# Sliding-window and gated linear attention block followed by a gated feed-forward network

A Trainium2 kernel in raw Bass, and a series of changes to it. Each change is traced through the code, then its result is given.

The kernel runs a prologue, then four token blocks of a mixer with sliding-window attention and gated linear attention, then a gated feed-forward stage over two halves of the tokens. Weight units stream through a ring of three `stage` slots and are split into high and low float32r parts, so that each product with them is three TensorE matmuls. TensorE accumulates into the PSUM buffers `dense` and `aux`; ScalarE and VectorE evacuate them, GpSimd takes small row statistics, and the SP queue moves weights, activations and the intermediate `h_mid`. Each engine has its own program, and counting semaphores such as `dense_done`, `w_lo_ready` and `res_added` order one engine's accesses against another's.

## The inputs

The reference program's inputs, by name, type and shape:

~~~text
x: float32 [1, 2048, 1024]
meta_tokens: float32 [16, 1024]
norm1_w: float32 [1, 1024]
w_in: float32 [1, 1024, 2320]
gla_gate_w2: float32 [1, 16, 256]
gla_gate_b: float32 [1, 256]
gla_norm_w: float32 [1, 128]
swa_sinks: float32 [1, 8]
w_out: float32 [1, 1024, 1024]
norm2_w: float32 [1, 1024]
w_gate: float32 [1, 1024, 2816]
w_up: float32 [1, 1024, 2816]
w_down: float32 [1, 2816, 1024]
final_norm_w: float32 [1024]
~~~

## The kernel

This version passes the check below. Parts that the changes do not touch are left out, as marked.

~~~python
from contextlib import ExitStack
import concourse.bass as bass
from concourse import mybir
F32 = mybir.dt.float32
F32R = mybir.dt.float32r
BF16 = mybir.dt.bfloat16
ALU = mybir.AluOpType
ACT = mybir.ActivationFunctionType
AX_X = mybir.AxisListType.X
P = 128
D = 1024
KT_N = D // P
CH = 64
META = 16
DH = 64
KEYS = CH + META + P
PREV = CH + META
QH = 8
GH = 4
DK = 64
DV = 128
BT = 4
BLK = BT * P
BLOCKS = 4
SUPER = 2
F_TILES = 22
GROUPS = F_TILES // 2
HALF = 512
UNIT = 1024
RING = 3
RANK = 16
EPS = 1e-6
SV, GK, GLR = 0, 128, 384
NARROW = 400
U_NARROW, U_Q, U_K, U_GQ, U_GV, U_GG, U_OUT = 0, 4, 8, 9, 11, 15, 19
UNITS = 27
FFN_UNITS = 6 * GROUPS
C_ID, C_TRI, C_CHUNK, CONSTS = 0, 128, 256, 258
M_ROW, M_MASK, M_MASK0, MASKS = 0, 128, 336, 544
def quarter(b, u, c):
    return 4 * (UNITS * b + u) + c + 1
def build(nc, x, meta, n1w, n2w, fw, w_block, w_ffn, w2b, gw, sinks, consts, masks, h_mid, out):
    with ExitStack() as outer:
        def alloc(stack, name, shape, dt=F32):
            return stack.enter_context(nc.sbuf_tensor(name, shape, dt))
        def sem(name):
            return outer.enter_context(nc.semaphore(name))
# ... lines 48 to 55 left out
        dense = outer.enter_context(nc.psum_tensor("dense", [P, 4, HALF], F32))
        aux = outer.enter_context(nc.psum_tensor("aux", [P, 4, HALF], F32))
        ident = cst[:, C_ID:C_ID + P]
        tri = cst[:, C_TRI:C_TRI + P]
        c_in = sem("c_in")
        def wait_alone(eng, *waits):
            for _, value in waits:
                eng.compute_val(value)
            eng.wait_ge(c_in, 16 * 7)
            for signal, value in waits:
                eng.wait_ge(signal, value)
        w_loaded = [sem(f"w_loaded{i}") for i in range(RING)]
        w_hi_ready = sem("w_hi_ready")
        w_lo_ready = sem("w_lo_ready")
        dense_done = sem("dense_done")
        ffn_done = sem("ffn_done")
        def load_unit(sp, slot, src):
            sp.dma_start(stage[slot][:], src).then_inc(w_loaded[slot], 16)
# ... lines 74 to 76 left out
        def split_lo(dve, n, slot):
            dve.wait_ge(w_hi_ready, n + 1)
            nc.vector.tensor_tensor(w_lo[slot][:], stage[slot][:], w_hi[slot][:].bitcast(F32),
                                    ALU.subtract).then_inc(w_lo_ready, 1)
        def three_pass(out_ap, a_hi, a_lo, b_hi, b_lo, first, last):
            nc.tensor.matmul(out_ap, a_hi, b_lo, start=first, stop=False)
            nc.tensor.matmul(out_ap, a_lo, b_hi, start=False, stop=False)
            return nc.tensor.matmul(out_ap, a_hi, b_hi, start=False, stop=last)
# ... lines 85 to 110 left out
        gwb = alloc(mixer, "gwb", [P, DV])
        def load_x(eng, b):
            eng.dma_start(xn[:], x[b]).then_inc(x_in, 16)
        def norm1_squares(act, b):
            act.wait_ge(x_in, 16 * (b + 1))
            for t in range(BT):
                act.wait_ge(ss1_ready, BT * b + t)
                nc.scalar.activation(junk[:], xn[:, t, :], ACT.Square,
                                     accum_out=ss1[:, t:t + 1]).then_inc(ss1_ready, 1)
        def norm1_rstd(pool, b):
            pool.wait_ge(ms1_ready, b + 1)
            nc.gpsimd.tensor_tensor(rstd1[:], ms1[:], neg_half[:, 0:BT], ALU.pow).then_inc(rstd1_ready, 1)
        def norm1_mean(dve, b):
            dve.wait_ge(ss1_ready, BT * b + BT)
            nc.vector.tensor_scalar(ms1[:], ss1[:], 1.0 / D, EPS, ALU.mult, ALU.add).then_inc(ms1_ready, 1)
        def norm1_scale(dve, b):
            dve.wait_ge(rstd1_ready, b + 1)
            for t in range(BT):
                nc.vector.tensor_scalar(xn[:, t, :], xn[:, t, :], rstd1[:, t:t + 1], None,
                                        ALU.mult).then_inc(xn_ready, 1)
        def norm1_transpose(pe, b, k):
            for t in range(BT):
                last = nc.tensor.transpose(aux[:, k % 4, t * P:(t + 1) * P], xn[:, t, k * P:(k + 1) * P], ident)
            last.then_inc(xt_ready, 1)
        def norm1_hi(act, b, k):
            act.wait_ge(xt_ready, KT_N * b + k + 1)
            nc.scalar.activation(hn_hi[:, k, :], aux[:, k % 4, :], ACT.Copy,
                                 scale=n1[:, k:k + 1]).then_inc(xt_hi, 1)
        def norm1_lo(dve, b, k):
            dve.wait_ge(xt_hi, KT_N * b + k + 1)
            nc.vector.scalar_tensor_tensor(out=hn_lo[:, k, :], in0=aux[:, k % 4, :], scalar=n1[:, k:k + 1],
                                           in1=hn_hi[:, k, :].bitcast(F32), op0=ALU.mult,
                                           op1=ALU.subtract).then_inc(xt_lo, 1)
        with ExitStack() as st:
            WK, WN, WV = 0, 1, 5
# ... lines 146 to 163 left out
            with nc.Block() as block:
                @block.sync
                def _(sp):
                    sp.dma_start(mx[:], meta).then_inc(m_in, 16)
                    for dst, src in ((cst, consts), (masks_in, masks), (n1, n1w), (n2, n2w), (w2, w2b), (gwb, gw), (sinki, sinks)):
                        sp.dma_start(dst[:], src).then_inc(c_in, 16)
                    sp.dma_start(wm[:, WK, :], w_block[U_K]).then_inc(mw_in, 16)
                    for i in range(4):
                        sp.dma_start(wm[:, WN + i, :], w_block[U_NARROW + i]).then_inc(mw_in, 16)
                    for i in range(4):
                        sp.dma_start(wm[:, WV + i, :], w_block[U_GV + i]).then_inc(mw_in, 16)
                    load_x(sp, 0)
                    for u in range(RING):
                        load_unit(sp, u, w_block[u])
                @block.scalar
                def _(act):
                    nc.scalar.preload_act_table_set("natural_log_exp_and_others")
                    act.wait_ge(m_in, 16)
                    nc.scalar.activation(junk[0:META, :], mx[:], ACT.Square, accum_out=mss[:]).then_inc(m_act, 1)
                    act.wait_ge(m_pe, 4)
                    nc.scalar.activation(ga[:], aux[0:META, 1, 0:GH * DK], ACT.Abs).then_inc(m_act, 1)
                    act.wait_ge(m_act, 2)
                    nc.scalar.activation(gb[:], ga[:], ACT.Exp, scale=-1.0).then_inc(m_act, 1)
                    act.wait_ge(m_act, 3)
                    nc.scalar.activation(ga[:], gb[:], ACT.Ln, bias=1.0).then_inc(m_act, 1)
                    act.wait_ge(m_pe, 5)
                    nc.scalar.activation(ga[:], aux[0:META, 2, 0:GH * DK], ACT.Exp).then_inc(m_act, 1)
                    norm1_squares(act, 0)
                    for k in range(KT_N):
                        norm1_hi(act, 0, k)
                    for u in range(RING):
                        split_hi(act, u, u, 0)
                @block.gpsimd
                def _(pool):
                    nc.gpsimd.memset(neg_half[:], -0.5).then_inc(m_pool, 1)
                    pool.wait_ge(m_act, 1)
                    nc.gpsimd.tensor_scalar(mms[:], mss[:], 1.0 / D, EPS, ALU.mult, ALU.add).then_inc(m_pool, 1)
                    pool.wait_ge(m_pool, 2)
                    nc.gpsimd.tensor_tensor(mrs[:], mms[:], neg_half[0:META, 0:1], ALU.pow).then_inc(m_pool, 1)
                    norm1_rstd(pool, 0)
                @block.vector
                def _(dve):
                    nc.vector.memset(mg[:], 1.0)
                    nc.vector.memset(keys[:, BT, 0:CH], 0.0)
                    nc.vector.memset(v_prev[0:CH, BT, :], 0.0).then_inc(m_dve, 1)
                    dve.wait_ge(c_in, 16 * 7)
                    nc.vector.tensor_copy(row_ind[:], masks_in[:, M_ROW:M_ROW + P])
                    nc.vector.tensor_copy(mask[:, 0, :], masks_in[:, M_MASK0:M_MASK0 + KEYS])
                    nc.vector.tensor_copy(mask[:, 1, :], masks_in[:, M_MASK:M_MASK + KEYS])
                    nc.vector.tensor_copy(sinkb[:].rearrange("p (s g j) -> p s g j", s=2, g=2),
                                          sinki[:].rearrange("p (g s j) -> p s g j", s=2, g=2)).then_inc(m_dve, 1)
                    dve.wait_ge(m_dve, 2)
                    nc.vector.tensor_scalar(nsink[:], sinkb[:], -1.0, None, ALU.mult).then_inc(m_dve, 1)
                    dve.wait_ge(m_pool, 3)
                    nc.vector.tensor_scalar(mx[:], mx[:], mrs[:], None, ALU.mult).then_inc(m_dve, 1)
                    dve.wait_ge(m_pe, 1)
                    nc.vector.tensor_tensor(mt[:], aux[:, 0, 0:KT_N * META].rearrange("p (k m) -> p k m", k=KT_N),
                                            n1[:].unsqueeze(2).to_broadcast([P, KT_N, META]),
                                            ALU.mult).then_inc(m_dve, 1)
                    dve.wait_ge(m_pe, 2)
                    for t in range(BT + 1):
                        nc.vector.tensor_copy(keys[:, t, CH:PREV], aux[:, 1, 0:META])
                        nc.vector.tensor_copy(v_prev[CH:PREV, t, :], aux[0:META, 2, SV:SV + P])
                    nc.vector.tensor_copy(mn[:], aux[0:META, 2, 0:NARROW])
                    nc.vector.tensor_copy(mv[:], aux[0:META, 3, :]).then_inc(m_dve, 1)
                    dve.wait_ge(m_pe, 3)
                    nc.vector.tensor_copy(mg[0:RANK, :], aux[0:RANK, 0, 0:META]).then_inc(m_dve, 1)
                    dve.wait_ge(m_act, 4)
                    nc.vector.scalar_tensor_tensor(out=gb[:], in0=aux[0:META, 1, 0:GH * DK], scalar=0.0,
                                                   in1=ga[:], op0=ALU.min, op1=ALU.subtract).then_inc(m_dve, 1)
                    dve.wait_ge(m_act, 5)
                    nc.vector.tensor_tensor(gb[:], mn[:, GK:GK + GH * DK], ga[:], ALU.mult).then_inc(m_dve, 1)
                    dve.wait_ge(m_pe, 6)
                    nc.vector.tensor_copy(state[:, 2 * BT - 1, :, :],
                                          aux[:, 3, 0:2 * DV].rearrange("p (a v) -> p a v", a=2)).then_inc(m_dve, 1)
                    norm1_mean(dve, 0)
                    norm1_scale(dve, 0)
                    for k in range(KT_N):
                        norm1_lo(dve, 0, k)
                    for u in range(RING):
                        split_lo(dve, u, u)
                @block.tensor
                def _(pe):
                    pe.wait_ge(c_in, 16 * 7)
                    pe.wait_ge(m_dve, 4)
                    for k in range(KT_N):
                        last = nc.tensor.transpose(aux[:, 0, k * META:(k + 1) * META], mx[:, k * P:(k + 1) * P],
                                                   ident[0:META, 0:META])
                    last.then_inc(m_pe, 1)
                    pe.wait_ge(m_dve, 5)
                    pe.wait_ge(mw_in, 16 * 9)
# ... lines 255 to 261 left out
                    for k in range(KT_N):
                        last = nc.tensor.matmul(aux[0:META, 3, :], mt[:, k, :],
                                                wm[:, WV + k // 2, (k % 2) * HALF:(k % 2 + 1) * HALF],
                                                start=k == 0, stop=k == KT_N - 1)
                    last.then_inc(m_pe, 1)
                    pe.wait_ge(m_dve, 6)
                    nc.tensor.transpose(aux[0:RANK, 0, 0:META], mn[:, GLR:GLR + RANK],
# ... lines 269 to 275 left out
                    for h in range(GH):
                        last = nc.tensor.matmul(aux[(h % 2) * DK:(h % 2 + 1) * DK, 3, (h // 2) * DV:(h // 2 + 1) * DV],
                                                gb[:, h * DK:(h + 1) * DK], mv[:, h * DV:(h + 1) * DV],
                                                start=True, stop=True)
                    last.then_inc(m_pe, 1)
                    pe.wait_ge(m_dve, 10)
                    pe.wait_ge(xn_ready, BT)
# ... lines 283 to 342 left out
        denom_ready = sem("denom_ready")
        pt_prev_out = sem("pt_prev_out")
        swa_out = sem("swa_out")
        state_ready = sem("state_ready")
        o_out_dve = sem("o_out_dve")
        gss_ready = sem("gss_ready")
        gms_ready = sem("gms_ready")
        gla_scaled = sem("gla_scaled")
        gla_out = sem("gla_out")
        silu_step = sem("silu_step")
        gg_out = sem("gg_out")
        mt_lo = sem("mt_lo")
        res_added = sem("res_added")
        grs_ready = sem("grs_ready")
        sgw_ready = sem("sgw_ready")
        def next_unit(b, u, last):
            v = u + RING
            if v < UNITS:
                return w_block[v]
            return w_ffn[v - UNITS] if last else w_block[v - UNITS]
        def p1_retire_load(sp, b, u, last):
            sp.wait_ge(w_lo_ready, UNITS * b + u + 1)
            load_unit(sp, u % RING, next_unit(b, u, last))
        def p1_retire_hi(act, b, u):
            act.wait_ge(dense_done, quarter(b, u, 3))
            split_hi(act, UNITS * b + u + RING, u % RING, (UNITS // RING) * b + u // RING + 1)
        def p1_retire_lo(dve, b, u):
            split_lo(dve, UNITS * b + u + RING, u % RING)
        def load_xr(sp, b, half):
            sp.wait_ge(h_stored, 16 * (2 * b + half))
            sp.dma_start(xr[:], x[b][:, :, half * HALF:(half + 1) * HALF]).then_inc(xr_in, 16)
        def store_h(sp, b, half):
            sp.wait_ge(res_added, 8 * b + 4 * half + 4)
            sp.dma_start(h_mid[2 * b + half], xr[:].rearrange("p t n -> p (t n)")).then_inc(h_stored, 16)
        def sp_block(sp, b, last):
            for u in range(UNITS):
                p1_retire_load(sp, b, u, last)
                if u == 5:
                    load_xr(sp, b, 0)
                if u == U_K and not last:
                    sp.wait_ge(xt_ready, KT_N * b + KT_N)
                    load_x(sp, b + 1)
                if u == UNITS - 2:
                    store_h(sp, b, 0)
                    load_xr(sp, b, 1)
            store_h(sp, b, 1)
        def pe_block(pe, b, last):
            def unit(u):
                pe.wait_ge(w_lo_ready, UNITS * b + u + 1)
            def feature_quarter(u, bank, c):
                s = u % RING
                for k in (2 * c, 2 * c + 1):
                    w = slice(k * P, (k + 1) * P)
# ... lines 396 to 398 left out
            def token_quarter(u, q, t, a_hi, a_lo, cols):
                s = u % RING
                for i in range(2):
                    k = 2 * q + i
                    w = slice(i * HALF, i * HALF + cols)
                    ins = three_pass(dense[:, t, 0:cols], a_hi[:, k, t * P:(t + 1) * P],
                                     a_lo[:, k, t * P:(t + 1) * P], w_hi[s][:, w], w_lo[s][:, w],
                                     k == 0, k == KT_N - 1)
                ins.then_inc(dense_done, 1)
            for q in range(4):
                unit(U_NARROW + q)
                pe.wait_ge(xt_lo, KT_N * b + 2 * q + 2)
                for t in range(BT):
                    if q == 0 and t == 0:
                        pe.wait_ge(res_added, 2 * BT * b)
                    token_quarter(U_NARROW + q, q, t, hn_hi, hn_lo, NARROW)
            def rank_transposes():
                pe.wait_ge(narrow_out, BT * b + BT)
                for t in range(BT):
                    ins = nc.tensor.transpose(aux[0:RANK, 0, t * P:(t + 1) * P],
                                              narrow[:, t, GLR:GLR + RANK], ident)
                ins.then_inc(rank_ready, 1)
# ... lines 421 to 436 left out
            for j in range(5):
                unit(U_Q + j)
                if j < 4:
                    pe.wait_ge(narrow_out, BT * b + j + 1)
                else:
                    pe.wait_ge(q_out, 4 * b + 1)
# ... lines 443 to 450 left out
            def scores(s):
                t, hs = divmod(s, 2)
                if s == 0:
                    pe.wait_ge(q_out, 4 * b + 4)
                    pe.wait_ge(k_out, b + 1)
                    pe.wait_ge(decay_exp, 2 * b + 2)
                else:
# ... lines 458 to 555 left out
            def mix_transposes(k):
# ... lines 557 to 566 left out
                ins.then_inc(mt_ready, 1)
            def out_unit(half, q):
                u = U_OUT + 4 * half + q
                unit(u)
                pe.wait_ge(mt_lo, KT_N * b + 2 * q + 2)
                for t in range(BT):
                    if q == 0 and half == 0:
                        pe.wait_ge(gg_out, BT * b + t + 1)
                    if q == 0 and half == 1:
                        pe.wait_ge(res_added, 8 * b + t + 1)
                    token_quarter(u, q, t, mix_hi, mix_lo, HALF)
            def next_norm(k0):
# ... lines 579 to 600 left out
            out_unit(1, 3)
        def act_block(act, b, last):
            def retire(u):
                p1_retire_hi(act, b, u)
            def q_evacuate(j):
                act.wait_ge(dense_done, quarter(b, U_Q + j, 3))
                if j == 0:
                    act.wait_ge(gss_ready, 2 * b)
                nc.scalar.activation(q_sb[:, j, :], dense[:, j, :], ACT.Copy).then_inc(q_out, 1)
            for u in range(4):
                retire(u)
            q_evacuate(0)
            retire(4)
            act.wait_ge(rank_ready, b + 1)
            nc.scalar.activation(rank_t[0:RANK, :], aux[0:RANK, 0, :], ACT.Copy).then_inc(rank_out, 1)
            q_evacuate(1)
            retire(5)
            act.wait_ge(logit_ready, b + 1)
            act.wait_ge(kdec_ready, b)
            nc.scalar.activation(gate_a[:].rearrange("p (a n) -> p a n", a=2), aux[:, 2:4, :],
                                 ACT.Abs).then_inc(gate_act, 1)
            act.wait_ge(gate_act, 3 * b + 1)
            nc.scalar.activation(gate_a[:], gate_a[:], ACT.Exp, scale=-1.0).then_inc(gate_act, 1)
            act.wait_ge(gate_act, 3 * b + 2)
            nc.scalar.activation(gate_a[:], gate_a[:], ACT.Ln, bias=1.0).then_inc(gate_act, 1)
# ... lines 626 to 665 left out
            def o_evacuate(hf):
                act.wait_ge(o_ready, 2 * b + hf + 1)
                nc.scalar.activation(
                    gv_sb[:, 2 * hf:2 * hf + 2, :].rearrange("p t (a j v) -> p t a j v", a=2, j=2)[:, :, :, 0, :],
                    aux[:, hf, :].rearrange("p (t a v) -> p t a v", t=2, a=2), ACT.Copy).then_inc(o_out_act, 1)
                act.wait_ge(o_out_act, 2 * b + hf + 1)
                act.wait_ge(o_out_dve, 2 * b + hf + 1)
                nc.scalar.activation(q_sb[:, 2 * hf:2 * hf + 2, :], gv_sb[:, 2 * hf:2 * hf + 2, :],
                                     ACT.Square).then_inc(sq_ready, 1)
            retire(U_GG + 1)
            o_evacuate(0)
            retire(U_GG + 2)
            o_evacuate(1)
            for t in range(BT):
                act.wait_ge(dense_done, quarter(b, U_GG + 3, t))
                act.wait_ge(gg_out, BT * b + max(t - 1, 0))
                nc.scalar.activation(ge[:, t % 2, :], dense[:, t, :], ACT.Exp, scale=-1.0).then_inc(gexp, 1)
            retire(U_GG + 3)
            def mix_evacuate(k):
                act.wait_ge(mt_ready, KT_N * b + k + 1)
                nc.scalar.activation(mix_hi[:, k, :], aux[:, k % 4, :], ACT.Copy).then_inc(mt_hi, 1)
            for k in range(4):
# ... lines 688 to 703 left out
                for k in range(4, 8):
                    norm1_hi(act, b + 1, k)
            retire(U_OUT + 7)
        def dve_block(dve, b, last):
            def retire(u):
                p1_retire_lo(dve, b, u)
            dve.wait_ge(k_out, b)
            dve.wait_ge(narrow_out, BT * b)
            nc.vector.tensor_copy(keys[:, 0, 0:CH], keys[:, BT, 0:CH])
            nc.vector.tensor_copy(v_prev[0:CH, 0, :], v_prev[0:CH, BT, :]).then_inc(carried, 1)
            for u in range(3):
                retire(u)
            dve.wait_ge(carried, b + 1)
            for t in range(BT):
                dve.wait_ge(dense_done, quarter(b, U_NARROW + 3, t))
                nc.vector.tensor_copy(v_prev[0:CH, t + 1, :], dense[CH:P, t, SV:SV + P])
                nc.vector.tensor_copy(narrow[:, t, :], dense[:, t, 0:NARROW]).then_inc(narrow_out, 1)
            retire(3)
            retire(4)
# ... lines 723 to 730 left out
            nc.vector.tensor_tensor(gate_b[:].rearrange("p (t n) -> p t n", t=BT), narrow[:, :, GK:GK + GH * DK],
                                    gate_a[:].rearrange("p (t n) -> p t n", t=BT), ALU.mult).then_inc(kdec_ready, 1)
            dve.wait_ge(dense_done, quarter(b, U_K, 3))
            kd = dense[:, 0, :].rearrange("p (t n) -> p t n", t=BT)
            nc.vector.tensor_copy(keys[:, 0:BT, PREV:KEYS], kd)
            nc.vector.tensor_copy(keys[:, 1:BT + 1, 0:CH], kd[:, :, CH:P]).then_inc(k_out, 1)
            retire(8)
            def row_max(s):
                r, hs = s % 2, s % 2
                dve.wait_ge(scores_ready, 8 * b + s + 1)
                nc.vector.tensor_reduce(smax[:, r, :].rearrange("p (g j) -> p g j", g=2),
                                        aux[:, 0:2, 0:2 * KEYS].rearrange("p g (j k) -> p g j k", j=2),
                                        AX_X, ALU.max).then_inc(smax_ready, 1)
                dve.wait_ge(smax_ready, 8 * b + s + 1)
                sk = nsink[:, hs * 4:hs * 4 + 4]
                nc.vector.scalar_tensor_tensor(out=nmax[:, r, :], in0=smax[:, r, :], scalar=-(DH ** -0.5), in1=sk,
                                               op0=ALU.mult, op1=ALU.min).then_inc(nmax_ready, 1)
                dve.wait_ge(nmax_ready, 16 * b + 2 * s + 1)
                nc.vector.tensor_tensor(esink_in[:, r, :], nmax[:, r, :], sk, ALU.subtract).then_inc(nmax_ready, 1)
            row_max(0)
            for s in range(8):
# ... lines 752 to 756 left out
                dve.wait_ge(exp_done, 8 * b + s + 1)
                nc.vector.tensor_tensor(denom[:, r, :], rowsum[:, r, :], esink[:, r, :], ALU.add).then_inc(denom_ready, 1)
                dve.wait_ge(denom_ready, 16 * b + 2 * s + 1)
                nc.vector.reciprocal(rden[:, r, :], denom[:, r, :]).then_inc(denom_ready, 1)
# ... lines 761 to 763 left out
                nc.vector.tensor_tensor(o.rearrange("p g j d -> p g j d"),
                                        aux[:, 2, 0:4 * DH].rearrange("p (g j d) -> p g j d", g=2, j=2),
                                        rden[:, r, :].rearrange("p (g j) -> p g j", g=2).unsqueeze(3)
                                        .to_broadcast([P, 2, 2, DH]), ALU.mult).then_inc(swa_out, 1)
                for c in range(3 + 3 * s, 6 + 3 * s):
                    if c < 24 and c % 4 == 3:
# ... lines 770 to 772 left out
            for c in range(2 * BT):
                t, i = divmod(c, 2)
                if c % 4 == 0:
                    dve.wait_ge(u_ready, 2 * b + c // 4 + 1)
                    dve.wait_ge(decay_exp, 2 * b + 2)
                for p in range(2):
                    if p == 0:
                        dve.wait_ge(state_ready, 16 * b + 2 * c)
                    o = (t % 2) * 256 + p * DV
                    nc.vector.scalar_tensor_tensor(
                        out=state[:, c, p, :], in0=state[:, (c - 1) % (2 * BT), p, :],
                        scalar=chunk_g[:, t * 4 + p * 2 + i:t * 4 + p * 2 + i + 1],
                        in1=aux[:, 2 * i + t // 2, o:o + DV], op0=ALU.mult, op1=ALU.add).then_inc(state_ready, 1)
            retire(U_GG + 1)
            def o_evacuate(hf):
                dve.wait_ge(o_ready, 2 * b + hf + 1)
                nc.vector.tensor_copy(
                    gv_sb[:, 2 * hf:2 * hf + 2, :].rearrange("p t (a j v) -> p t a j v", a=2, j=2)[:, :, :, 1, :],
                    aux[:, 2 + hf, :].rearrange("p (t a v) -> p t a v", t=2, a=2)).then_inc(o_out_dve, 1)
            def o_squares(hf):
                dve.wait_ge(sq_ready, 2 * b + hf + 1)
                nc.vector.tensor_reduce(gss[:, 8 * hf:8 * hf + 8],
                                        q_sb[:, 2 * hf:2 * hf + 2, :].rearrange("p t (h v) -> p (t h) v", h=GH),
                                        AX_X, ALU.add).then_inc(gss_ready, 1)
                dve.wait_ge(gss_ready, 2 * b + hf + 1)
                c = slice(8 * hf, 8 * hf + 8)
                nc.vector.tensor_scalar(gms[:, c], gss[:, c], 1.0 / DV, EPS, ALU.mult, ALU.add).then_inc(gms_ready, 1)
            o_evacuate(0)
            retire(U_GG + 2)
            o_evacuate(1)
            o_squares(0)
            o_squares(1)
            for t in range(BT):
                n = BT * b + t
                dve.wait_ge(gexp, n + 1)
                nc.vector.tensor_scalar(ge[:, t % 2, :], ge[:, t % 2, :], 1.0, None, ALU.add).then_inc(silu_step, 1)
                dve.wait_ge(silu_step, 2 * n + 1)
                nc.vector.reciprocal(ge[:, t % 2, :], ge[:, t % 2, :]).then_inc(silu_step, 1)
                dve.wait_ge(silu_step, 2 * n + 2)
                dve.wait_ge(gla_out, 2 * b)
                nc.vector.tensor_tensor(sg[:, t, :], dense[:, t, :], ge[:, t % 2, :], ALU.mult).then_inc(gg_out, 1)
            retire(U_GG + 3)
            def mix_evacuate(k):
                dve.wait_ge(mt_hi, KT_N * b + k + 1)
                nc.vector.tensor_tensor(mix_lo[:, k, :], aux[:, k % 4, :], mix_hi[:, k, :].bitcast(F32),
                                        ALU.subtract).then_inc(mt_lo, 1)
            for k in range(4):
                mix_evacuate(k)
            for hf in range(2):
# ... lines 822 to 824 left out
                nc.vector.tensor_tensor(v, v, grs[:, 8 * hf:8 * hf + 8].unsqueeze(2).to_broadcast([P, 8, DV]),
                                        ALU.mult).then_inc(gla_scaled, 1)
            for hf in range(2):
                dve.wait_ge(gla_scaled, 2 * b + hf + 1)
                dve.wait_ge(sgw_ready, BT * b + 2 * hf + 2)
                nc.vector.tensor_tensor(gv_sb[:, 2 * hf:2 * hf + 2, :], gv_sb[:, 2 * hf:2 * hf + 2, :],
                                        sg[:, 2 * hf:2 * hf + 2, :], ALU.mult).then_inc(gla_out, 1)
            retire(U_OUT)
            retire(U_OUT + 1)
            for k in range(4, 8):
                mix_evacuate(k)
            if not last:
                norm1_mean(dve, b + 1)
                norm1_scale(dve, b + 1)
            retire(U_OUT + 2)
            def residual(half):
                dve.wait_ge(xr_in, 16 * (2 * b + half + 1))
                for t in range(BT):
                    dve.wait_ge(dense_done, quarter(b, U_OUT + 4 * half + 3, t))
                    nc.vector.tensor_tensor(xr[:, t, :], dense[:, t, :], xr[:, t, :], ALU.add).then_inc(res_added, 1)
            residual(0)
            retire(U_OUT + 3)
# ... lines 847 to 851 left out
            retire(U_OUT + 6)
            if not last:
                for k in range(4, 8):
                    norm1_lo(dve, b + 1, k)
            residual(1)
            retire(U_OUT + 7)
        def pool_block(pool, b, last):
            for hf in range(2):
                c = slice(8 * hf, 8 * hf + 8)
                pool.wait_ge(gms_ready, 2 * b + hf + 1)
                pool.wait_ge(gla_scaled, 2 * b)
                nc.gpsimd.tensor_tensor(grs[:, c], gms[:, c], neg_half[:, c], ALU.pow).then_inc(grs_ready, 1)
            for t in range(BT):
                pool.wait_ge(gg_out, BT * b + t + 1)
                v = sg[:, t, :].rearrange("p (h v) -> p h v", h=GH)
                nc.gpsimd.tensor_tensor(v, v, gwb[:].unsqueeze(1).to_broadcast([P, GH, DV]),
                                        ALU.mult).then_inc(sgw_ready, 1)
            if not last:
                norm1_rstd(pool, b + 1)
        def run_blocks(eng, program):
            with eng.Fori(0, BLOCKS - 1) as b:
                program(eng, b, False)
            program(eng, BLOCKS - 1, True)
        with nc.Block() as block:
            @block.sync
            def _(sp):
                run_blocks(sp, sp_block)
                sp.wait_ge(h_stored, 16 * 2 * BLOCKS)
            @block.tensor
            def _(pe):
                run_blocks(pe, pe_block)
            @block.scalar
            def _(act):
                nc.scalar.preload_act_table_set("natural_log_exp_and_others")
                run_blocks(act, act_block)
            @block.vector
            def _(dve):
                nc.vector.memset(rank_t[:], 1.0)
                run_blocks(dve, dve_block)
            @block.gpsimd
            def _(pool):
                run_blocks(pool, pool_block)
        mixer.close()
        ffn = outer.enter_context(ExitStack())
        ST = 2 * BT
        h = [alloc(ffn, f"h{i}", [P, 2, 2, BT, HALF]) for i in range(SUPER)]
        hs = alloc(ffn, "hs", [P, BT, HALF])
        n2_hi = alloc(ffn, "n2_hi", [P, KT_N, 2 * BLK], F32R)
# ... lines 900 to 920 left out
        act_lo = sem("act_lo")
        h_added = sem("h_added")
        fin_ready = sem("fin_ready")
        stored = sem("stored")
        GP = 8 + 2 * ST
        NORMS = (0, 1, 2, 3)
        def norm2_squares(act, turn, sb):
            which = turn
            for bb in range(2):
                for t in range(BT):
                    act.wait_ge(ss2_ready, ST * turn + bb * BT + t)
                    ins = nc.scalar.activation(junk[:].rearrange("p (a n) -> p a n", a=2), h[sb][:, bb, :, t, :],
                                               ACT.Square, accum_out=ss2[:, which, bb * BT + t:bb * BT + t + 1])
                    ins.then_inc(ss2_ready, 1)
        def norm2_rstd(pool, which, turn):
            pool.wait_ge(ss2_ready, ST * turn)
            nc.gpsimd.tensor_scalar(ms2[:, which, :], ss2[:, which, :], 1.0 / D, EPS,
                                    ALU.mult, ALU.add).then_inc(ms2_ready, 1)
            pool.wait_ge(ms2_ready, turn)
            nc.gpsimd.tensor_tensor(rs2[:, which, :], ms2[:, which, :], neg_half[:, 0:ST],
                                    ALU.pow).then_inc(rs2_ready, 1)
        def group_pe(pe, sb, g):
            G = GROUPS * sb + g
            n = UNITS * BLOCKS + 6 * G
            for fi in range(2):
                for up in range(2):
                    u = 2 * fi + up
                    pe.wait_ge(w_lo_ready, n + u + 1)
                    pe.wait_ge(mul_done if up else silu_done, 2 * (2 * G + fi))
                    for th in range(2):
                        for k in range(KT_N):
                            w = slice(k * P, (k + 1) * P)
                            m = slice(th * BLK, (th + 1) * BLK)
                            ins = three_pass(aux[:, 2 * up + th, :], w_hi[u % RING][:, w], w_lo[u % RING][:, w],
                                             n2_hi[:, k, m], n2_lo[:, k, m], k == 0, k == KT_N - 1)
                        ins.then_inc(ffn_done, 1)
            pe.wait_ge(w_lo_ready, n + 6)
            for o in range(2 * ST):
                tile, nn = divmod(o, 2)
                if o % ST == 0:
                    pe.wait_ge(act_lo, 2 * (2 * G + 1) + o // ST + 1)
                pe.wait_ge(h_added, 2 * ST * G + max(o - 3, 0))
                for fi in range(2):
                    s = (4 + fi) % RING
                    ins = three_pass(dense[:, o % 4, :], a_hi[fi][:, tile * P:(tile + 1) * P],
                                     a_lo[fi][:, tile * P:(tile + 1) * P], w_hi[s][:, nn * HALF:(nn + 1) * HALF],
                                     w_lo[s][:, nn * HALF:(nn + 1) * HALF], fi == 0, fi == 1)
                ins.then_inc(ffn_done, 1)
        def unit_pieces(u):
            return 2 * u + 2 if u < 4 else GP
        def group_act(act, sb, g, final):
            G = GROUPS * sb + g
            def retire(u):
                if not (final and u >= 3):
                    act.wait_ge(ffn_done, GP * G + unit_pieces(u))
                    split_hi(act, 0, u % RING, (UNITS * BLOCKS) // RING + 2 * G + u // RING + 1)
            for fi in range(2):
                F = 2 * G + fi
                for th in range(2):
                    act.wait_ge(ffn_done, GP * G + 4 * fi + th + 1)
                    act.wait_ge(mul_done, 2 * F)
                    nc.scalar.activation(gate_s[:, th, :], aux[:, th, :], ACT.Silu).then_inc(silu_done, 1)
                retire(2 * fi)
                for th in range(2):
                    act.wait_ge(mul_done, 2 * F + th + 1)
                    nc.scalar.activation(a_hi[fi][:, th * BLK:(th + 1) * BLK], a_f[:, th, :],
                                         ACT.Copy).then_inc(act_hi, 1)
# ... lines 988 to 990 left out
        def group_dve(dve, sb, g, final):
            G = GROUPS * sb + g
            n = UNITS * BLOCKS + 6 * G
            def retire(u):
                if not (final and u >= 3):
                    split_lo(dve, n + u + RING, u % RING)
            for fi in range(2):
                F = 2 * G + fi
                retire(2 * fi)
                for th in range(2):
                    m = slice(th * BLK, (th + 1) * BLK)
                    dve.wait_ge(ffn_done, GP * G + 4 * fi + 2 + th + 1)
                    dve.wait_ge(silu_done, 2 * F + th + 1)
                    nc.vector.tensor_tensor(a_f[:, th, :], aux[:, 2 + th, :], gate_s[:, th, :],
                                            ALU.mult).then_inc(mul_done, 1)
                    dve.wait_ge(act_hi, 2 * F + th + 1)
                    nc.vector.tensor_tensor(a_lo[fi][:, m], a_f[:, th, :], a_hi[fi][:, m].bitcast(F32),
                                            ALU.subtract).then_inc(act_lo, 1)
                retire(2 * fi + 1)
            for o in range(2 * ST):
# ... lines 1011 to 1013 left out
                dst = h[sb][:, bb, nn, t, :]
                nc.vector.tensor_tensor(dst, dense[:, o % 4, :], dst, ALU.add).then_inc(h_added, 1)
            retire(4)
            retire(5)
        def group_sp(sp, sb, g, final):
            G = GROUPS * sb + g
# ... lines 1020 to 1048 left out
            def _(sp):
                for sb in range(SUPER):
                    for bb in range(2):
                        for nn in range(2):
                            sp.dma_start(h[sb][:, bb, nn, :, :].rearrange("p t n -> p (t n)"),
                                         h_mid[4 * sb + 2 * bb + nn]).then_inc(h_in[sb], 16)
                sp.dma_start(fwb[:], fw).then_inc(fw_in, 16)
                for sb in range(SUPER):
                    run_groups(sp, sb, group_sp, False)
            @block.tensor
            def _(pe):
                for sb in range(SUPER):
                    for r in range(4):
                        bb, nn = divmod(r, 2)
                        pe.wait_ge(hs_ready, 4 * sb + r + 1)
                        for kk in range(4):
                            if r > 0:
                                pe.wait_ge(n2_lo_ready, 16 * sb + 4 * (r - 1) + kk + 1)
                            elif sb > 0 and kk == 0:
                                pe.wait_ge(h_added, 2 * ST * GROUPS * sb)
                            for t in range(BT):
                                ins = nc.tensor.transpose(dense[:, kk, t * P:(t + 1) * P],
                                                          hs[:, t, kk * P:(kk + 1) * P], ident)
                            ins.then_inc(ht_ready, 1)
                    pe.wait_ge(n2_lo_ready, 16 * (sb + 1))
                    run_groups(pe, sb, group_pe)
            @block.scalar
            def _(act):
                nc.scalar.preload_act_table_set("silu_and_others")
                for sb in range(SUPER):
                    act.wait_ge(h_in[sb], 64)
                    norm2_squares(act, sb, sb)
                for sb in range(SUPER):
                    for r in range(4):
                        bb, nn = divmod(r, 2)
                        for kk in range(4):
                            k = 4 * nn + kk
                            act.wait_ge(ht_ready, 16 * sb + 4 * r + kk + 1)
                            nc.scalar.activation(n2_hi[:, k, bb * BLK:(bb + 1) * BLK], dense[:, kk, :], ACT.Copy,
                                                 scale=n2[:, k:k + 1]).then_inc(n2_hi_ready, 1)
                    run_groups(act, sb, group_act, False)
                    act.wait_ge(h_added, 2 * ST * GROUPS * (sb + 1))
                    norm2_squares(act, SUPER + sb, sb)
            @block.gpsimd
            def _(pool):
                for turn in range(2 * SUPER):
                    norm2_rstd(pool, turn, turn + 1)
                for sb in range(SUPER):
                    final_store(pool, sb)
                pool.wait_ge(stored, 16 * SUPER * ST)
            @block.vector
            def _(dve):
                for sb in range(SUPER):
                    for r in range(4):
                        bb, nn = divmod(r, 2)
                        dve.wait_ge(rs2_ready, sb + 1)
                        if sb + r > 0:
                            dve.wait_ge(ht_ready, 16 * sb + 4 * r)
                        for t in range(BT):
                            ins = nc.vector.tensor_scalar(hs[:, t, :], h[sb][:, bb, nn, t, :],
                                                          rs2[:, sb, bb * BT + t:bb * BT + t + 1], None, ALU.mult)
                        ins.then_inc(hs_ready, 1)
                        for kk in range(4):
                            k = 4 * nn + kk
                            m = slice(bb * BLK, (bb + 1) * BLK)
                            dve.wait_ge(n2_hi_ready, 16 * sb + 4 * r + kk + 1)
                            nc.vector.scalar_tensor_tensor(out=n2_lo[:, k, m], in0=dense[:, kk, :],
                                                           scalar=n2[:, k:k + 1], in1=n2_hi[:, k, m].bitcast(F32),
                                                           op0=ALU.mult, op1=ALU.subtract).then_inc(n2_lo_ready, 1)
                    run_groups(dve, sb, group_dve, False)
                    final_dve(dve, sb)
# ... lines 1120 to 1124 left out
def kernel(x, meta_tokens, norm1_w, w_in, gla_gate_w2, gla_gate_b, gla_norm_w, swa_sinks, w_out,
# ... lines 1126 to 1167 left out
    def tiles(w):
        return np.ascontiguousarray(np.asarray(w).reshape(KT_N, P).T)
# ... lines 1170 to 1181 left out
    args = {n: nc.dram_tensor(f"in_{n}", a.shape, F32, kind="ExternalInput").ap() for n, a in arrays.items()}
    h_mid = nc.dram_tensor("h_mid", (2 * BLOCKS, P, BT * HALF), F32).ap()
    out = nc.dram_tensor("out_0", (BLOCKS, BT, P, D), F32, kind="ExternalOutput").ap()
# ... lines 1185 to 1189 left out
~~~

## The check

Each version is built for the chip and then run in the instruction-level simulator with its race detector on. The run must end, and the outputs must be finite and agree with the reference within bounds. A version can fail by a data race (a PSUM bank conflict among them), a semaphore race, a deadlock, NaN or inf, wrong values, a read of memory that it has not written, or a refusal by the build. The simulator fills memory that was never written with NaN and refuses most reads of bytes that still belong to an earlier tile.

## Change 1, to the kernel above

~~~diff
--- before.py
+++ after.py
@@ -928,7 +928,8 @@
             which = turn
             for bb in range(2):
                 for t in range(BT):
-                    act.wait_ge(ss2_ready, ST * turn + bb * BT + t)
+                    if turn + bb + t > 0:
+                        act.wait_ge(ss2_ready, ST * turn + bb * BT + t)
                     ins = nc.scalar.activation(junk[:].rearrange("p (a n) -> p a n", a=2), h[sb][:, bb, :, t, :],
                                                ACT.Square, accum_out=ss2[:, which, bb * BT + t:bb * BT + t + 1])
                     ins.then_inc(ss2_ready, 1)
@@ -946,7 +947,8 @@
                 for up in range(2):
                     u = 2 * fi + up
                     pe.wait_ge(w_lo_ready, n + u + 1)
-                    pe.wait_ge(mul_done if up else silu_done, 2 * (2 * G + fi))
+                    if fi == 1:
+                        pe.wait_ge(mul_done if up else silu_done, 2 * (2 * G + fi))
                     for th in range(2):
                         for k in range(KT_N):
                             w = slice(k * P, (k + 1) * P)
~~~

The change skips the `ss2_ready` wait before the very first `Square` of `norm2_squares`, and makes `group_pe` wait on `silu_done` or `mul_done` only when `fi` is 1. Two things are to be checked: whether every read of `aux` for one group is finished before the next group's `fi == 0` matmuls overwrite it, and whether the first `Square` into `junk` and `ss2` has no earlier access to wait for.

In `group_pe`, `fi == 0` overwrites `aux[:, 0]` and `aux[:, 1]` for `up` 0, then `aux[:, 2]` and `aux[:, 3]` for `up` 1. `Silu` reads the first pair and increments `silu_done`. The multiply into `a_f` reads the second pair after `dve.wait_ge(silu_done, 2 * F + th + 1)` and increments `mul_done`. The skipped thresholds for group G are both 4G.

Group G-1 ends with matmuls behind `pe.wait_ge(act_lo, 2 * (2 * G + 1) + o // ST + 1)`, which from `o` = 8 on equals 4G. Each `act_lo` increment follows `dve.wait_ge(act_hi, 2 * F + th + 1)`, and ScalarE writes that `a_hi` piece only after `mul_done` has the same count. So TensorE enters group G with 4G multiplies and 4G `Silu` reads finished. At G = 0 the skipped thresholds are 0.

`turn + bb + t` is 0 for one `Square` of the 32, where the old threshold was `ST * 0 + 0 * BT + 0`. A wait for 0 holds nothing back. Turn 1's first `Square` still waits for 8, so the writes to `junk` stay chained.

Verdict: it passes the check.

Result: the version passed the check.

## Change 2, on top of change 1

~~~diff
--- before.py
+++ after.py
@@ -114,7 +114,8 @@
         def norm1_squares(act, b):
             act.wait_ge(x_in, 16 * (b + 1))
             for t in range(BT):
-                act.wait_ge(ss1_ready, BT * b + t)
+                if t > 0:
+                    act.wait_ge(ss1_ready, BT * b + t)
                 nc.scalar.activation(junk[:], xn[:, t, :], ACT.Square,
                                      accum_out=ss1[:, t:t + 1]).then_inc(ss1_ready, 1)
         def norm1_rstd(pool, b):
@@ -369,23 +370,26 @@
         def p1_retire_lo(dve, b, u):
             split_lo(dve, UNITS * b + u + RING, u % RING)
         def load_xr(sp, b, half):
-            sp.wait_ge(h_stored, 16 * (2 * b + half))
             sp.dma_start(xr[:], x[b][:, :, half * HALF:(half + 1) * HALF]).then_inc(xr_in, 16)
         def store_h(sp, b, half):
             sp.wait_ge(res_added, 8 * b + 4 * half + 4)
             sp.dma_start(h_mid[2 * b + half], xr[:].rearrange("p t n -> p (t n)")).then_inc(h_stored, 16)
+            sp.wait_ge(h_stored, 16 * (2 * b + half + 1))
         def sp_block(sp, b, last):
-            for u in range(UNITS):
+            for u in range(RING, UNITS):
                 p1_retire_load(sp, b, u, last)
-                if u == 5:
-                    load_xr(sp, b, 0)
                 if u == U_K and not last:
                     sp.wait_ge(xt_ready, KT_N * b + KT_N)
                     load_x(sp, b + 1)
                 if u == UNITS - 2:
                     store_h(sp, b, 0)
                     load_xr(sp, b, 1)
+            if not last:
+                for u in range(RING):
+                    p1_retire_load(sp, b + 1, u, last)
             store_h(sp, b, 1)
+            if not last:
+                load_xr(sp, b + 1, 0)
         def pe_block(pe, b, last):
             def unit(u):
                 pe.wait_ge(w_lo_ready, UNITS * b + u + 1)
@@ -410,7 +414,7 @@
                 pe.wait_ge(xt_lo, KT_N * b + 2 * q + 2)
                 for t in range(BT):
                     if q == 0 and t == 0:
-                        pe.wait_ge(res_added, 2 * BT * b)
+                        pe.wait_ge(carried, b + 1)
                     token_quarter(U_NARROW + q, q, t, hn_hi, hn_lo, NARROW)
             def rank_transposes():
                 pe.wait_ge(narrow_out, BT * b + BT)
@@ -604,8 +608,6 @@
                 p1_retire_hi(act, b, u)
             def q_evacuate(j):
                 act.wait_ge(dense_done, quarter(b, U_Q + j, 3))
-                if j == 0:
-                    act.wait_ge(gss_ready, 2 * b)
                 nc.scalar.activation(q_sb[:, j, :], dense[:, j, :], ACT.Copy).then_inc(q_out, 1)
             for u in range(4):
                 retire(u)
@@ -616,7 +618,6 @@
             q_evacuate(1)
             retire(5)
             act.wait_ge(logit_ready, b + 1)
-            act.wait_ge(kdec_ready, b)
             nc.scalar.activation(gate_a[:].rearrange("p (a n) -> p a n", a=2), aux[:, 2:4, :],
                                  ACT.Abs).then_inc(gate_act, 1)
             act.wait_ge(gate_act, 3 * b + 1)
@@ -678,7 +679,8 @@
             o_evacuate(1)
             for t in range(BT):
                 act.wait_ge(dense_done, quarter(b, U_GG + 3, t))
-                act.wait_ge(gg_out, BT * b + max(t - 1, 0))
+                if t > 1:
+                    act.wait_ge(gg_out, BT * b + t - 1)
                 nc.scalar.activation(ge[:, t % 2, :], dense[:, t, :], ACT.Exp, scale=-1.0).then_inc(gexp, 1)
             retire(U_GG + 3)
             def mix_evacuate(k):
@@ -707,8 +709,6 @@
         def dve_block(dve, b, last):
             def retire(u):
                 p1_retire_lo(dve, b, u)
-            dve.wait_ge(k_out, b)
-            dve.wait_ge(narrow_out, BT * b)
             nc.vector.tensor_copy(keys[:, 0, 0:CH], keys[:, BT, 0:CH])
             nc.vector.tensor_copy(v_prev[0:CH, 0, :], v_prev[0:CH, BT, :]).then_inc(carried, 1)
             for u in range(3):
@@ -776,7 +776,7 @@
                     dve.wait_ge(u_ready, 2 * b + c // 4 + 1)
                     dve.wait_ge(decay_exp, 2 * b + 2)
                 for p in range(2):
-                    if p == 0:
+                    if p == 0 and c > 0:
                         dve.wait_ge(state_ready, 16 * b + 2 * c)
                     o = (t % 2) * 256 + p * DV
                     nc.vector.scalar_tensor_tensor(
@@ -809,7 +809,6 @@
                 dve.wait_ge(silu_step, 2 * n + 1)
                 nc.vector.reciprocal(ge[:, t % 2, :], ge[:, t % 2, :]).then_inc(silu_step, 1)
                 dve.wait_ge(silu_step, 2 * n + 2)
-                dve.wait_ge(gla_out, 2 * b)
                 nc.vector.tensor_tensor(sg[:, t, :], dense[:, t, :], ge[:, t % 2, :], ALU.mult).then_inc(gg_out, 1)
             retire(U_GG + 3)
             def mix_evacuate(k):
@@ -859,7 +858,6 @@
             for hf in range(2):
                 c = slice(8 * hf, 8 * hf + 8)
                 pool.wait_ge(gms_ready, 2 * b + hf + 1)
-                pool.wait_ge(gla_scaled, 2 * b)
                 nc.gpsimd.tensor_tensor(grs[:, c], gms[:, c], neg_half[:, c], ALU.pow).then_inc(grs_ready, 1)
             for t in range(BT):
                 pool.wait_ge(gg_out, BT * b + t + 1)
@@ -875,8 +873,10 @@
         with nc.Block() as block:
             @block.sync
             def _(sp):
+                load_xr(sp, 0, 0)
+                for u in range(RING):
+                    p1_retire_load(sp, 0, u, False)
                 run_blocks(sp, sp_block)
-                sp.wait_ge(h_stored, 16 * 2 * BLOCKS)
             @block.tensor
             def _(pe):
                 run_blocks(pe, pe_block)
@@ -928,7 +928,7 @@
             which = turn
             for bb in range(2):
                 for t in range(BT):
-                    if turn + bb + t > 0:
+                    if bb + t > 0:
                         act.wait_ge(ss2_ready, ST * turn + bb * BT + t)
                     ins = nc.scalar.activation(junk[:].rearrange("p (a n) -> p a n", a=2), h[sb][:, bb, :, t, :],
                                                ACT.Square, accum_out=ss2[:, which, bb * BT + t:bb * BT + t + 1])
@@ -961,7 +961,8 @@
                 tile, nn = divmod(o, 2)
                 if o % ST == 0:
                     pe.wait_ge(act_lo, 2 * (2 * G + 1) + o // ST + 1)
-                pe.wait_ge(h_added, 2 * ST * G + max(o - 3, 0))
+                if o > 3:
+                    pe.wait_ge(h_added, 2 * ST * G + o - 3)
                 for fi in range(2):
                     s = (4 + fi) % RING
                     ins = three_pass(dense[:, o % 4, :], a_hi[fi][:, tile * P:(tile + 1) * P],
@@ -980,7 +981,6 @@
                 F = 2 * G + fi
                 for th in range(2):
                     act.wait_ge(ffn_done, GP * G + 4 * fi + th + 1)
-                    act.wait_ge(mul_done, 2 * F)
                     nc.scalar.activation(gate_s[:, th, :], aux[:, th, :], ACT.Silu).then_inc(silu_done, 1)
                 retire(2 * fi)
                 for th in range(2):
~~~

The change drops or narrows many waits, gates the narrow matmuls on `carried`, and moves the first `RING` unit loads and the `xr` load to the preceding block's end. Two things are to be checked: whether each turn's first `Square` in `norm2_squares` is ordered after the previous turn's last write to `junk`, and whether `carried` at `b + 1` implies that `residual(1)` has finished reading `dense`.

`norm2_squares` writes all of `junk` in each of its 8 `Square` steps and adds 1 to `ss2_ready` after each. ScalarE runs turn 0 and turn 1 in succession, with only `act.wait_ge(h_in[sb], 64)` between. Turn 0's last step (`bb` = 1, `t` = 3) waits for 7 and raises the count to 8. In the version it starts from, turn 1's first step waited for 8; under `if bb + t > 0:` it waits for no `Square`, and `h_in[1]` counts only the four loads of `h[1]`.

The wait for 7 covers seven steps and leaves the eighth uncovered. The Trainium skill's page "ScalarE: Activation LUTs" states that back-to-back ACTIVATEs overlap, so the two writes to `junk` are unordered. The sums go to separate `ss2` columns, so what the detector refuses is the pair of writes to `junk`.

`carried` is raised by the `v_prev` copy opening `dve_block`. On VectorE's in-order queue `residual(1)` stands ahead of it, with the subtract of `retire(U_OUT + 7)` and the `keys` copy between, so that place holds.

Verdict: it fails with a data race.

Result: the version failed with a data race.

~~~text
RaceCondition: Single-core race (core 0)
WRITE(junk) without proper synchronization with prior op WRITE(junk) which is Activation instruction #492, but this WRITE is only synchronized with Activation instructions through #491.
Prior Instruction I-6254 : ACT Activation wait:S[ss2_ready]>=7 out=[dt.bfloat16@junk_set:[[1024, 128], [1, 1024]], dt.float32@ss2_set+7:[[32, 128], [1, 1]]] in=[dt.float32@h0_set+5632:[[8192, 128], [2048, 2], [1, 512]], 0, 1, 0] func=ActivationFunctionType.Square  update:S[ss2_ready]++1
Current Instruction I-6256 : ACT Activation wait:S[h_in1]>=64 out=[dt.bfloat16@junk_set:[[1024, 128], [1, 1024]], dt.float32@ss2_set+8:[[32, 128], [1, 1]]] in=[dt.float32@h1_set:[[8192, 128], [2048, 2], [1, 512]], 0, 1, 0] func=ActivationFunctionType.Square  update:S[ss2_ready]++1
~~~

## Change 3, to the kernel above

~~~diff
--- before.py
+++ after.py
@@ -59,10 +59,9 @@
         tri = cst[:, C_TRI:C_TRI + P]
         c_in = sem("c_in")
         def wait_alone(eng, *waits):
-            for _, value in waits:
-                eng.compute_val(value)
+            values = [v if isinstance(v, int) else eng.snap(v) for _, v in waits]
             eng.wait_ge(c_in, 16 * 7)
-            for signal, value in waits:
+            for (signal, _), value in zip(waits, values):
                 eng.wait_ge(signal, value)
         w_loaded = [sem(f"w_loaded{i}") for i in range(RING)]
         w_hi_ready = sem("w_hi_ready")
@@ -114,15 +113,13 @@
         def norm1_squares(act, b):
             act.wait_ge(x_in, 16 * (b + 1))
             for t in range(BT):
-                act.wait_ge(ss1_ready, BT * b + t)
-                nc.scalar.activation(junk[:], xn[:, t, :], ACT.Square,
-                                     accum_out=ss1[:, t:t + 1]).then_inc(ss1_ready, 1)
+                last = nc.scalar.activation(junk[:], xn[:, t, :], ACT.Square, accum_out=ss1[:, t:t + 1])
+            last.then_inc(ss1_ready, 1)
         def norm1_rstd(pool, b):
+            wait_alone(pool, (ss1_ready, b + 1))
+            nc.gpsimd.tensor_scalar(ms1[:], ss1[:], 1.0 / D, EPS, ALU.mult, ALU.add).then_inc(ms1_ready, 1)
             pool.wait_ge(ms1_ready, b + 1)
             nc.gpsimd.tensor_tensor(rstd1[:], ms1[:], neg_half[:, 0:BT], ALU.pow).then_inc(rstd1_ready, 1)
-        def norm1_mean(dve, b):
-            dve.wait_ge(ss1_ready, BT * b + BT)
-            nc.vector.tensor_scalar(ms1[:], ss1[:], 1.0 / D, EPS, ALU.mult, ALU.add).then_inc(ms1_ready, 1)
         def norm1_scale(dve, b):
             dve.wait_ge(rstd1_ready, b + 1)
             for t in range(BT):
@@ -236,7 +233,6 @@
                     dve.wait_ge(m_pe, 6)
                     nc.vector.tensor_copy(state[:, 2 * BT - 1, :, :],
                                           aux[:, 3, 0:2 * DV].rearrange("p (a v) -> p a v", a=2)).then_inc(m_dve, 1)
-                    norm1_mean(dve, 0)
                     norm1_scale(dve, 0)
                     for k in range(KT_N):
                         norm1_lo(dve, 0, k)
@@ -346,13 +342,13 @@
         state_ready = sem("state_ready")
         o_out_dve = sem("o_out_dve")
         gss_ready = sem("gss_ready")
-        gms_ready = sem("gms_ready")
         gla_scaled = sem("gla_scaled")
         gla_out = sem("gla_out")
         silu_step = sem("silu_step")
         gg_out = sem("gg_out")
         mt_lo = sem("mt_lo")
         res_added = sem("res_added")
+        gms_ready = sem("gms_ready")
         grs_ready = sem("grs_ready")
         sgw_ready = sem("sgw_ready")
         def next_unit(b, u, last):
@@ -791,12 +787,10 @@
                     aux[:, 2 + hf, :].rearrange("p (t a v) -> p t a v", t=2, a=2)).then_inc(o_out_dve, 1)
             def o_squares(hf):
                 dve.wait_ge(sq_ready, 2 * b + hf + 1)
+                dve.wait_ge(gms_ready, 2 * b)
                 nc.vector.tensor_reduce(gss[:, 8 * hf:8 * hf + 8],
                                         q_sb[:, 2 * hf:2 * hf + 2, :].rearrange("p t (h v) -> p (t h) v", h=GH),
                                         AX_X, ALU.add).then_inc(gss_ready, 1)
-                dve.wait_ge(gss_ready, 2 * b + hf + 1)
-                c = slice(8 * hf, 8 * hf + 8)
-                nc.vector.tensor_scalar(gms[:, c], gss[:, c], 1.0 / DV, EPS, ALU.mult, ALU.add).then_inc(gms_ready, 1)
             o_evacuate(0)
             retire(U_GG + 2)
             o_evacuate(1)
@@ -834,7 +828,6 @@
             for k in range(4, 8):
                 mix_evacuate(k)
             if not last:
-                norm1_mean(dve, b + 1)
                 norm1_scale(dve, b + 1)
             retire(U_OUT + 2)
             def residual(half):
@@ -855,9 +848,16 @@
                     norm1_lo(dve, b + 1, k)
             residual(1)
             retire(U_OUT + 7)
+        def load_xr(pool, b, half):
+            pool.dma_start(xr[:], x[b][:, :, half * HALF:(half + 1) * HALF]).then_inc(xr_in, 16)
         def pool_block(pool, b, last):
+            if not last:
+                wait_alone(pool, (xt_ready, KT_N * b + KT_N))
+                load_x(pool, b + 1)
             for hf in range(2):
                 c = slice(8 * hf, 8 * hf + 8)
+                wait_alone(pool, (gss_ready, 2 * b + hf + 1))
+                nc.gpsimd.tensor_scalar(gms[:, c], gss[:, c], 1.0 / DV, EPS, ALU.mult, ALU.add).then_inc(gms_ready, 1)
                 pool.wait_ge(gms_ready, 2 * b + hf + 1)
                 pool.wait_ge(gla_scaled, 2 * b)
                 nc.gpsimd.tensor_tensor(grs[:, c], gms[:, c], neg_half[:, c], ALU.pow).then_inc(grs_ready, 1)
@@ -868,6 +868,14 @@
                                         ALU.mult).then_inc(sgw_ready, 1)
             if not last:
                 norm1_rstd(pool, b + 1)
+            for half in range(2):
+                wait_alone(pool, (res_added, 8 * b + 4 * half + 4))
+                pool.dma_start(h_mid[2 * b + half], xr[:].rearrange("p t n -> p (t n)")).then_inc(h_stored, 16)
+                wait_alone(pool, (h_stored, 16 * (2 * b + half + 1)))
+                if half == 0:
+                    load_xr(pool, b, 1)
+                elif not last:
+                    load_xr(pool, b + 1, 0)
         def run_blocks(eng, program):
             with eng.Fori(0, BLOCKS - 1) as b:
                 program(eng, b, False)
@@ -876,7 +884,6 @@
             @block.sync
             def _(sp):
                 run_blocks(sp, sp_block)
-                sp.wait_ge(h_stored, 16 * 2 * BLOCKS)
             @block.tensor
             def _(pe):
                 run_blocks(pe, pe_block)
@@ -890,6 +897,7 @@
                 run_blocks(dve, dve_block)
             @block.gpsimd
             def _(pool):
+                load_xr(pool, 0, 0)
                 run_blocks(pool, pool_block)
         mixer.close()
         ffn = outer.enter_context(ExitStack())
@@ -924,16 +932,14 @@
         stored = sem("stored")
         GP = 8 + 2 * ST
         NORMS = (0, 1, 2, 3)
-        def norm2_squares(act, turn, sb):
-            which = turn
+        def norm2_squares(act, which, sb):
             for bb in range(2):
                 for t in range(BT):
-                    act.wait_ge(ss2_ready, ST * turn + bb * BT + t)
                     ins = nc.scalar.activation(junk[:].rearrange("p (a n) -> p a n", a=2), h[sb][:, bb, :, t, :],
                                                ACT.Square, accum_out=ss2[:, which, bb * BT + t:bb * BT + t + 1])
-                    ins.then_inc(ss2_ready, 1)
+            ins.then_inc(ss2_ready, 1)
         def norm2_rstd(pool, which, turn):
-            pool.wait_ge(ss2_ready, ST * turn)
+            pool.wait_ge(ss2_ready, turn)
             nc.gpsimd.tensor_scalar(ms2[:, which, :], ss2[:, which, :], 1.0 / D, EPS,
                                     ALU.mult, ALU.add).then_inc(ms2_ready, 1)
             pool.wait_ge(ms2_ready, turn)
~~~

The change moves the norm means to GpSimd, adds `xn` and `xr` transfers and `h_mid` stores there, and signals `ss1_ready` and `ss2_ready` once per set. Two things are to be checked: whether `sp_block` and `pool_block` together issue each transfer once, as the `x_in`, `xr_in` and `h_stored` counts assume, and whether successive `Square` writes to `junk` are ordered.

`sp_block` is not edited: it still calls `load_xr`, `load_x` and `store_h`. `pool_block` now also loads `x[b + 1]` into `xn`, loads both halves of `xr` and stores both halves to `h_mid`. Per non-final block `x_in` gains 32 where `act.wait_ge(x_in, 16 * (b + 1))` assumes 16, and `xr_in` and `h_stored` gain 64 each instead of 32. The second `def load_xr` also replaces the first for `sp_block`, which loses its `h_stored` wait. Every such transfer is issued twice, a real fault, but only after the prologue.

The prologue comes earlier. There `norm1_squares(act, 0)` issues four `Square` activations, each writing all of `junk`. The line `act.wait_ge(ss1_ready, BT * b + t)` is gone, and `last.then_inc(ss1_ready, 1)` signals once, after `t` = 3. `t` = 0 waits for `x_in`; `t` = 1 follows with no wait on `t` = 0, whose completion raises nothing.

ScalarE activations overlap back to back, so issue order does not finish the first write before the second. The first two of these four writes to `junk` are unsynchronised, ahead of any doubled transfer.

Verdict: it fails with a data race.

Result: the version failed with a data race.

~~~text
RaceCondition: Single-core race (core 0)
WRITE(junk) without proper synchronization with prior op WRITE(junk) which is Activation instruction #6, but this WRITE is only synchronized with Activation instructions through #4.
Prior Instruction I-87 : ACT Activation wait:S[x_in]>=16 out=[dt.bfloat16@junk_set:[[1024, 128], [1, 1024]], dt.float32@ss1_set:[[4, 128], [1, 1]]] in=[dt.float32@xn_set:[[4096, 128], [1, 1024]], 0, 1, 0] func=ActivationFunctionType.Square 
Current Instruction I-88 : ACT Activation out=[dt.bfloat16@junk_set:[[1024, 128], [1, 1024]], dt.float32@ss1_set+1:[[4, 128], [1, 1]]] in=[dt.float32@xn_set+1024:[[4096, 128], [1, 1024]], 0, 1, 0] func=ActivationFunctionType.Square 
~~~

## Change 4, to the kernel above

~~~diff
--- before.py
+++ after.py
@@ -604,8 +604,6 @@
                 p1_retire_hi(act, b, u)
             def q_evacuate(j):
                 act.wait_ge(dense_done, quarter(b, U_Q + j, 3))
-                if j == 0:
-                    act.wait_ge(gss_ready, 2 * b)
                 nc.scalar.activation(q_sb[:, j, :], dense[:, j, :], ACT.Copy).then_inc(q_out, 1)
             for u in range(4):
                 retire(u)
@@ -616,7 +614,6 @@
             q_evacuate(1)
             retire(5)
             act.wait_ge(logit_ready, b + 1)
-            act.wait_ge(kdec_ready, b)
             nc.scalar.activation(gate_a[:].rearrange("p (a n) -> p a n", a=2), aux[:, 2:4, :],
                                  ACT.Abs).then_inc(gate_act, 1)
             act.wait_ge(gate_act, 3 * b + 1)
~~~

The change removes the `gss_ready` wait before the first `q_evacuate` of a block and the `kdec_ready` wait before the `Abs` into `gate_a`. Two things are to be checked: whether the previous block's `o_squares` reductions have finished reading `q_sb` before `q_evacuate(0)` overwrites it, and whether the previous block's multiply into `gate_b` has finished reading `gate_a` before `Abs` overwrites it.

In `o_squares` the reduction reading `q_sb` increments `gss_ready`, and VectorE itself then waits in `dve.wait_ge(gss_ready, 2 * b + hf + 1)`. Only later does it run `residual`, adding 8 to `res_added` per block. TensorE's first narrow matmul of block b sits behind `pe.wait_ge(res_added, 2 * BT * b)`, the full count of the earlier blocks. `q_evacuate(0)` waits for `quarter(b, U_Q, 3)` = 108b + 20, beyond that block's 16 narrow increments. The Trainium skill's page "TensorE: Matmul & The Clock Gate" states that matmuls complete in program order, so that count implies the `res_added` wait was passed. The reductions of block b-1 are finished.

The multiply into `gate_b` reads `gate_a` before `row_max`, `o_squares` and `residual` in the same VectorE program. The `res_added` increments sit on later VectorE instructions, the adds in `residual`, and VectorE's queue is in order, so the wait for the last `res_added` covers this earlier multiply too. `Abs` comes after `q_evacuate(0)` in ScalarE's program, so the same `dense_done` wait stands ahead of it. Both overwrites follow the reads.

Verdict: it passes the check.

Result: the version passed the check.

## Change 5, to the kernel above

~~~diff
--- before.py
+++ after.py
@@ -385,7 +385,12 @@
                 if u == UNITS - 2:
                     store_h(sp, b, 0)
                     load_xr(sp, b, 1)
+            if not last:
+                for u in range(RING):
+                    p1_retire_load(sp, b + 1, u, last)
             store_h(sp, b, 1)
+            if not last:
+                load_xr(sp, b + 1, 0)
         def pe_block(pe, b, last):
             def unit(u):
                 pe.wait_ge(w_lo_ready, UNITS * b + u + 1)
@@ -410,7 +415,7 @@
                 pe.wait_ge(xt_lo, KT_N * b + 2 * q + 2)
                 for t in range(BT):
                     if q == 0 and t == 0:
-                        pe.wait_ge(res_added, 2 * BT * b)
+                        pe.wait_ge(carried, b + 1)
                     token_quarter(U_NARROW + q, q, t, hn_hi, hn_lo, NARROW)
             def rank_transposes():
                 pe.wait_ge(narrow_out, BT * b + BT)
~~~

The change adds the next block's first `RING` unit loads and its first `xr` load to the end of `sp_block`, and gates the narrow matmuls on `carried` instead of `res_added`. Two things are to be checked: whether each load into `stage` and `xr` is issued once, as the `w_loaded` and `xr_in` counts assume, and whether `carried` at `b + 1` implies that `residual(1)` has finished reading `dense`.

`sp_block` still loops `for u in range(UNITS):`, so block 1 itself calls `p1_retire_load(sp, 1, 0, False)`. The added loop makes the identical call at the end of block 0. Slot 0 receives 1 load in the prologue and 9 in block 0, so the added one is the eleventh and block 1's own is the twelfth. Both wait for `w_lo_ready` at 28, so the second is not held back.

In block 1, `retire(0)` on ScalarE passes `(UNITS // RING) * b + u // RING + 1` = 10 to `split_hi`. The prologue passes 0 for the first load, so 10 means the eleventh. ScalarE therefore reads `stage[0]` while the twelfth load may still be writing it. The count also stays one load ahead, so `retire(3)` would accept this duplicate in place of its own unit. `xr` is likewise loaded twice for block 1, but its reader `residual(0)` comes after `retire(0)`.

`carried` follows `residual(1)` on VectorE's in-order queue, with a subtract and the `keys` copy between, so it covers the reads of `dense`. The unsynchronised read of `stage[0]` remains.

Verdict: it fails with a data race.

Result: the version failed with a data race.

~~~text
RaceCondition: Single-core race (core 0)
READ(stage0) without proper synchronization with prior op WRITE(stage0) that updates w_loaded0 to 192, but this READ only waited on w_loaded0 >= 176. The prior op is SDMA packets on HWDGE queue of SP (qSPDynamicHW) engines 0,1,2,3,4,5,6,7,8,9,10,11,12,13,14,15 (#57 on engine 0).
Prior Instruction I-308 :  SP DMACopy wait:S[w_lo_ready]>=R[SP_tmp_305] out=[dt.float32@stage0_set:[[1024, 128], [1, 1024]]] in=[dt.float32@in_w_block_set+393216:[[1024, 128], [1, 1024]]] queue=qSPDynamicHW mode=Copy oob_is_err=True cce_op=AluOpType.bypass single_packet=False ant_dge_precooked=True  update:S[w_loaded0]+=16
[cut]
~~~

## Change 6, to the kernel above

~~~diff
--- before.py
+++ after.py
@@ -678,7 +678,8 @@
             o_evacuate(1)
             for t in range(BT):
                 act.wait_ge(dense_done, quarter(b, U_GG + 3, t))
-                act.wait_ge(gg_out, BT * b + max(t - 1, 0))
+                if t > 1:
+                    act.wait_ge(gg_out, BT * b + t - 1)
                 nc.scalar.activation(ge[:, t % 2, :], dense[:, t, :], ACT.Exp, scale=-1.0).then_inc(gexp, 1)
             retire(U_GG + 3)
             def mix_evacuate(k):
@@ -707,8 +708,6 @@
         def dve_block(dve, b, last):
             def retire(u):
                 p1_retire_lo(dve, b, u)
-            dve.wait_ge(k_out, b)
-            dve.wait_ge(narrow_out, BT * b)
             nc.vector.tensor_copy(keys[:, 0, 0:CH], keys[:, BT, 0:CH])
             nc.vector.tensor_copy(v_prev[0:CH, 0, :], v_prev[0:CH, BT, :]).then_inc(carried, 1)
             for u in range(3):
~~~

The change keeps the `gg_out` wait before the `Exp` into `ge` only for `t > 1`, and removes the `k_out` and `narrow_out` waits opening `dve_block`. Two things are to be checked: whether the previous block's reads of both `ge` halves are finished before `Exp` overwrites them, and whether the previous block's writes to `keys[:, BT, 0:CH]` and `v_prev[0:CH, BT, :]` have landed before the carry copies read them.

`Exp` writes `ge[:, t % 2, :]`; VectorE adds 1, takes the reciprocal, and multiplies into `sg`, which increments `gg_out` four times per block. For `t` = 2 and 3 the thresholds stay 4b + 1 and 4b + 2. For `t` = 0 and 1 the dropped threshold was 4b, all multiplies of the earlier blocks. In block b-1 TensorE's `out_unit(0, 0)` waits in `pe.wait_ge(gg_out, BT * b + t + 1)`, up to 4b. `Exp` of block b waits for `quarter(b, U_GG + 3, t)` = 108b + 73 + t, counted by later matmuls, and matmuls complete in program order. Both halves of `ge` are free.

The carry copies read what block b-1 wrote on the same VectorE: `v_prev` ahead of the copy raising `narrow_out` to 4b, and `keys` by the copy raising `k_out` to b. TensorE passes `narrow_out` at 4b in its `U_Q` loop and `k_out` at b in `scores(0)`, before `out_unit(1, 3)` closes `pe_block`. `residual(1)` waits for that unit's `dense_done`, up to 108b, before VectorE enters block b. Both writes have landed.

Verdict: it passes the check.

Result: the version passed the check.
